# A change to a kernel

A Trainium2 kernel in Tile for eight cores. Each change is traced through the code before it is run; then its result is given, and at the end why.

## The inputs

From the reference program:

~~~python
D_MODEL = 1024
BATCH = 1
SEQ = 256
DEPTH = 2
CTX_LEN = 256
GRID_W = 64
MIX_WIDTH = D_MODEL
ATTN_HEAD_DIM = 64
ATTN_HEADS = MIX_WIDTH // (2 * ATTN_HEAD_DIM)
ATTN_KV_HEADS = ATTN_HEADS // 4
ATTN_GROUP = ATTN_HEADS // ATTN_KV_HEADS
ATTN_WIDTH = ATTN_HEADS * ATTN_HEAD_DIM
KV_WIDTH = ATTN_KV_HEADS * ATTN_HEAD_DIM
WINDOW = 128
BLOCK = 128
ROPE_BASE = 10000.0
RET_HEADS = 4
RET_WIDTH = MIX_WIDTH - ATTN_WIDTH
RET_V_DIM = RET_WIDTH // RET_HEADS
RET_QK_DIM = RET_V_DIM // 2
RET_QK_WIDTH = RET_HEADS * RET_QK_DIM
CHUNK = 128
IN_WIDTH = ATTN_WIDTH + 2 * KV_WIDTH + 2 * RET_QK_WIDTH + 2 * RET_WIDTH
D_FF = 256 * ((8 * D_MODEL // 3 + 255) // 256)
FFN_RESIDUAL = 0.5
N_MOD = 9
RMS_EPS = 1e-6
GN_EPS = 1e-5
NEG_INF = -1e30
kernel_name = 'hybrid_swa_retention_macaron_dit'
_drawn_inputs = setup_float32
def setup_float32(seed: int = 0) -> dict:
    key = jax.random.key(0)
    ks = jax.random.split(key, 18)
    nrm = jax.random.normal
    f32 = jnp.float32
    base_logit = jnp.log(2.0 ** (5.0 + jnp.arange(RET_HEADS, dtype=f32)) - 1.0)
    return {
        'x': nrm(ks[0], (BATCH, SEQ, D_MODEL), f32),
        'c': nrm(ks[1], (BATCH, D_MODEL), f32),
        'ctx': nrm(ks[2], (BATCH, CTX_LEN, D_MODEL), f32),
        'c_ctx': nrm(ks[3], (D_MODEL,), f32),
        'ada_w': nrm(ks[4], (DEPTH, D_MODEL, N_MOD * D_MODEL), f32) * (0.5 * D_MODEL ** -0.5),
        'ada_b': nrm(ks[5], (DEPTH, N_MOD * D_MODEL), f32) * 0.01,
        'norm_pre': 1.0 + 0.05 * nrm(ks[6], (DEPTH, 3, D_MODEL), f32),
        'norm_post': 1.0 + 0.05 * nrm(ks[7], (DEPTH, 3, D_MODEL), f32),
        'ffn1_wi': nrm(ks[8], (DEPTH, D_MODEL, 2 * D_FF), f32) * D_MODEL ** -0.5,
        'ffn1_wo': nrm(ks[9], (DEPTH, D_FF, D_MODEL), f32) * D_FF ** -0.5,
        'ffn2_wi': nrm(ks[10], (DEPTH, D_MODEL, 2 * D_FF), f32) * D_MODEL ** -0.5,
        'ffn2_wo': nrm(ks[11], (DEPTH, D_FF, D_MODEL), f32) * D_FF ** -0.5,
        'w_in': nrm(ks[12], (DEPTH, D_MODEL, IN_WIDTH), f32) * D_MODEL ** -0.5,
        'w_out': nrm(ks[13], (DEPTH, MIX_WIDTH, D_MODEL), f32) * MIX_WIDTH ** -0.5,
        'attn_sink': 0.5 * nrm(ks[14], (DEPTH, ATTN_HEADS), f32),
        'ret_decay_fwd': base_logit + 0.05 * nrm(ks[15], (DEPTH, RET_HEADS), f32),
        'ret_decay_bwd': base_logit + 0.05 * nrm(ks[16], (DEPTH, RET_HEADS), f32),
        'ret_gn': 1.0 + 0.05 * nrm(ks[17], (DEPTH, RET_WIDTH), f32),
    }
def setup_float32(seed=0):
    import zlib
    import numpy as np
    out = dict(_drawn_inputs(seed))
    spreads = {}
    factors = {}
    for name, (base, spread) in spreads.items():
        noise = np.random.default_rng([zlib.crc32(name.encode()), seed]).standard_normal(out[name].shape)
        drawn = base * np.exp(spread * noise) if base else spread * noise
        out[name] = jnp.asarray(drawn.astype(out[name].dtype))
    for name, factor in factors.items():
        out[name] = (out[name] * factor).astype(out[name].dtype)
    return out
def setup_inputs():
    return {k: jnp.asarray(v).astype(jnp.bfloat16) for k, v in setup_float32(0).items()}
~~~

## The kernel

This version passes the check below. Parts that the changes do not touch are left out, as marked.

~~~python
import numpy as np
from collections import deque
from math import inf
import concourse.bass as bass
from concourse import mybir
BF = mybir.dt.bfloat16
F32 = mybir.dt.float32
ALU = mybir.AluOpType
ACT = mybir.ActivationFunctionType
AX = mybir.AxisListType
G = [list(range(8))]
SH = ("core_a", "core_b", "hbm")
D = 1024
FF = 2816
FS = FF // 8
NPS, NST = 5, 2
FT = [(0, 128), (128, 128), (256, 96)]
LOOK = [0.2, 0.04]
class Plan:
    def __init__(self, slots):
        self.free = {"P": 0.0, "A": 0.0, "D": 0.0, "C": 0.0, "N": 0.0}
        self.slots = {k: [0.0] * n for k, n in slots.items()}
        self.held = {}
        self.ev = {}
        self.tasks = []
        self.warm = None
        self.cols = deque(maxlen=60)
        self.log = []
        self.rank = {}
        self.n = 0
    def add(self, gen, rank=0):
        self.tasks.append([gen, None, rank, self.n])
        self.n += 1
        self.step(self.tasks[-1], None)
    def step(self, t, val):
        try:
            t[1] = t[0].send(val)
        except StopIteration:
            self.tasks.remove(t)
    def bank(self, key):
        return "%s%d" % self.held[key]
    def rel(self, key, time):
        kind, i = self.held.pop(key)
        self.slots[kind][i] = time
    def run(self):
        while self.tasks:
            best = None
            cand = []
            for t in self.tasks:
                r = t[1]
                if r[0] == "W":
                    if r[1] in self.ev:
                        best = (-1, -1, 0, 0, t)
                        break
                    continue
                e, cost, ready = r[:3]
                prio = r[3] if len(r) > 3 else 0
                start = max(ready, self.free[e])
                for kind, key in (r[4] if len(r) > 4 else ()):
                    start = max(start, min(self.slots[kind]))
                if start == inf:
                    continue
                b = (start, prio, self.rank.get(t[2], t[2]), t[3], t)
                cand.append(b)
                if best is None or b[:4] < best[:4]:
                    best = b
            if best is not None and best[4][1][0] != "W":
                e = best[4][1][0]
                best = min((b for b in cand if b[4][1][0] == e),
                           key=lambda b: (b[0], b[1], b[2], b[3]))
            if best is not None and best[4][1][0] == "P" and self.warm and self.free["P"] > 1.0:
                gap = best[0] - self.free["P"]
                t0 = best[0] - 3.0
                need = 3400 - sum(c * min(1.0, (t - t0) / d) for t, d, c in self.cols if t > t0)
                cw = 0.215 if self.free["P"] < 6.5 else 0.135
                n = min(int(need / 256) + 1, int(0.9 * gap / cw))
                if n <= 0 and need > 600 and best[0] > 7:
                    n = 1
                if n > 0 and need > 0:
                    for _ in range(n):
                        self.warm()
                        self.free["P"] += cw
                        self.cols.append((self.free["P"], cw, 256))
                    continue
            assert best is not None, [(t[1], t[3]) for t in self.tasks]
            t = best[4]
            r = t[1]
            if r[0] == "W":
                self.step(t, self.ev[r[1]])
                continue
            end = best[0] + r[1]
            self.free[r[0]] = end
            if r[0] == "P":
                self.cols.append((end, r[1], r[1] * 1900 if r[1] > .21 else 60))
            for kind, key in (r[4] if len(r) > 4 else ()):
                i = self.slots[kind].index(min(self.slots[kind]))
                self.slots[kind][i] = inf
                self.held[key] = (kind, i)
            if r[0] == "C":
                self.log.append(round(best[0], 1))
            self.step(t, end)
RK = {(0, 0): (2, 3, 0, 1), (0, 1): (1, 2, 3, 0), (0, 2): (1, 0, 3, 2),
      (1, 0): (1, 0, 3, 2), (1, 1): (3, 1, 0, 2), (1, 2): (1, 3, 2, 0)}
LOADED = {(0, 1): 0, (0, "m"): 0, (0, 2): 39, (1, "a"): 64.5, (1, 1): 69.5, (1, "m"): 88, (1, 2): 95}
GR = {(0, 1): ((0,), (1,), (2,)), (0, 2): ((0, 1), (2,)),
      (1, 1): ((0,), (1,), (2,)), (1, 2): ((2,), (0, 1))}
PR = {"wi": 4, "wo": 0, "proj": 4, "projc": 2, "silu": 1, "gate": 0}
def input_shard_spec():
    return {
        "ffn1_wo": (None, SH, None),
        "ffn2_wo": (None, SH, None),
    }
def _tables():
# ... lines 114 to 133 left out
    q = np.arange(128)
    m0 = np.where(q[None, :] > q[:, None], -1e30, 0.0)
    m1 = np.where(q[:, None] > q[None, :], -1e30, 0.0)
    cb = np.concatenate([np.eye(128), perm, np.full((128, 128), 1.0 / 1024),
                         np.full((128, 128), 1.0 / 128), m0, m1], axis=1).astype(bf)
# ... lines 139 to 142 left out
    cv[0:64, 1, 64:192] = (np.eye(128) - 1.0 / 128)[64:128]
    return cb, cf, cv.reshape(128, 384).astype(bf)
def kernel(tc, ins, outs):
    nc = tc.nc
    V, S, PE, PL, SP = nc.vector, nc.scalar, nc.tensor, nc.gpsimd, nc.sync
    out = outs[0]
    from contextlib import ExitStack
    with ExitStack() as es:
        es.enter_context(nc.allow_low_precision(reason="bf16 storage of fp32-accumulated values"))
        es.enter_context(nc.allow_non_contiguous_dma(reason="small vectors"))
        cp = es.enter_context(tc.sbuf_pool(name="const", bufs=1))
        wp = es.enter_context(tc.sbuf_pool(name="wts", bufs=1))
        xp = es.enter_context(tc.sbuf_pool(name="xch", bufs=1))
        sp = es.enter_context(tc.sbuf_pool(name="work", bufs=3))
        pp = es.enter_context(tc.psum_pool(name="ps", bufs=1))
        pst = es.enter_context(tc.psum_pool(name="pst", bufs=1))
        pwm = es.enter_context(tc.psum_pool(name="pwm", bufs=1))
        S.preload_act_table_set("natural_log_exp_and_others")
        pid = SP.partition_id()
        pid2 = pid // 2
# ... lines 163 to 170 left out
        recv = [xp.tile([128, 8, 128], BF, name=f"recv{s}") for s in range(4)]
        uall = [xp.tile([128, 8, 128], BF, name=f"uall{s}") for s in range(4)]
        ypb = [xp.tile([128, 8, 128], BF, name=f"ypb{s}") for s in range(4)]
        ub = [xp.tile([128, 128], BF, name=f"ub{s}") for s in range(4)]
        ma = [xp.tile([128, 8, 4], F32, name="ma0"), xp.tile([128, 8, 6], F32, name="ma1"), xp.tile([128, 8, 8], F32, name="ma2"),
              xp.tile([128, 8, 18], F32, name="ma3")]
        ml = [xp.tile([128, 4], F32, name="ml0"), xp.tile([128, 6], F32, name="ml1"), xp.tile([128, 8], F32, name="ml2"),
              xp.tile([128, 18], F32, name="ml3")]
        cvec = cp.tile([16, 128], BF, name="cvec")
        S.dma_start(out=cvec[0:8, :], in_=ins["c"].rearrange("o (k p) -> (o k) p", p=128))
        S.dma_start(out=cvec[8:16, :], in_=ins["c_ctx"].rearrange("(k p) -> k p", p=128))
        cb = cp.tile([128, 6, 128], BF, name="cb")
        S.dma_start(out=cb[:], in_=cbd[:].rearrange("p (a b) -> p a b", b=128))
        nvec = cp.tile([96, 128], BF, name="nvec")
# ... lines 185 to 188 left out
        GRP = [(0, 0, 2), (0, 2048, 3), (0, 5120, 4), (1, 0, 9)]
        acol = [0, 256, 640, 0]
        adab_t = [cp.tile([n, 128], BF, name=f"adab{g}") for g, (_, _, n) in enumerate(GRP)]
        arow = [0, 2, 5, 9]
        adaw = {}
        W = {}
        flow = []
        depth = [3]
        def load(out, in_):
            ins_ = SP.dma_start(out=out, in_=in_).ins
            if len(flow) >= depth[0]:
                tc.add_manual_dep(ins_, flow[-depth[0]].name, mybir.DependencyInfo(
                    mybir.DependencyClass.Sync, mybir.DependencyReason.DATA), reason="bounded load depth")
            flow.append(ins_)
        def load_ada(g):
            l, c0, n = GRP[g]
            if l not in adaw:
                adaw[l] = wp.tile([128, 8, 1152], BF, name=f"adaw{l}", tag="ada", bufs=2)
            o = acol[g]
            src = ins["ada_w"][l].rearrange("(k p) n -> p k n", p=128)
            ks = 2 if g == 3 else 4
            for k in range(0, 8, ks):
                load(out=adaw[l][:, k:k + ks, o:o + n * 128], in_=src[:, k:k + ks, bass.ds(pid * (n * 128) + c0, n * 128)])
            load(out=adab_t[g][:],
                 in_=ins["ada_b"][l, bass.ds(pid * (n * 128) + c0, n * 128)].rearrange("(j p) -> j p", p=128))
        def load_wi(l, f):
            wi = wp.tile([128, 8, 2, FS], BF, name=f"wi{l}{f}", tag="wi", bufs=2)
            src = ins[f"ffn{f}_wi"][l].rearrange("(k p) (g n) -> p k g n", p=128, g=2)
            for kh in range(2):
                for g in range(2):
                    load(out=wi[:, kh * 4:kh * 4 + 4, g, :],
                         in_=src[:, kh * 4:kh * 4 + 4, g, bass.ds(pid * FS, FS)])
            W[(l, f)] = [wi, None]
        def load_wo(l, f):
            wo = wp.tile([128, 3, D], BF, name=f"wo{l}{f}", tag="wo", bufs=2)
            for j, (o, n) in enumerate(FT):
                load(out=wo[0:n, j, :], in_=ins[f"ffn{f}_wo"][l][o:o + n, :])
            W[(l, f)][1] = wo
        def load_ffn(l, f):
            load_wi(l, f)
            load_wo(l, f)
        def load_mix(l):
            wm = wp.tile([128, 8, 8, 64], BF, name=f"wm{l}")
            src = ins["w_in"][l].rearrange("(k p) n -> p k n", p=128)
            offs = [pid * 64, pid2 * 64 + 768, pid4 * 64 + 512, pid2 * 64 + 1024,
                    pid4 * 64 + 640, pidx * 64 + 1280, pid * 64 + 1280, pid * 64 + 1792]
            for c, o in enumerate(offs):
                load(out=wm[:, :, c, :], in_=src[:, :, bass.ds(o, 64)])
            wo = wp.tile([128, D], BF, name=f"wmo{l}")
            load(out=wo[0:64, :], in_=ins["w_out"][l][bass.ds(pid * 64, 64), :])
            load(out=wo[64:128, :], in_=ins["w_out"][l][bass.ds(pid * 64 + 512, 64), :])
            W[(l, "m")] = (wm, wo)
        load_ada(0)
        xin = cp.tile([64, D], BF, name="xin")
# ... lines 243 to 249 left out
        cv = cp.tile([128, 2, 192], BF, name="cv")
        load(cv[:], cvd[:].rearrange("p (a b) -> p a b", b=192))
        cf = cp.tile([128, 2, 256], F32, name="cf")
# ... lines 253 to 261 left out
        rd = cp.tile([128, 2, 2], BF, name="rd")
        sk = cp.tile([128, 2], BF, name="sk")
        gn = cp.tile([128, 2], BF, name="gn")
        def load_head():
            for j, nm in enumerate(("ret_decay_fwd", "ret_decay_bwd")):
                S.dma_start(out=rd[:, :, j:j + 1], in_=ins[nm][:, bass.ds(apid2, 1)].partition_broadcast(128))
            S.dma_start(out=sk[:].unsqueeze(2), in_=ins["attn_sink"][:, bass.ds(apid, 1)].partition_broadcast(128))
            S.dma_start(out=gn[64:128, :], in_=ins["ret_gn"][:, bass.ds(apid * 64, 64)].rearrange("l p -> p l"))
        NSEM = 49
        cc = es.enter_context(tc.collective(
            replica_groups=G, sems=NSEM,
            shared_outs=[t[:] for t in (*recv, *uall, *ma)]))
        semi = iter(cc.sems)
        def gather(dst, src):
            rv = next(semi)
            n = cc.remote_dma_broadcast_einops(dst[:], src, remote_sem=rv, repeat="R p f -> S p R f")
            cc.wait_inc(rv, n, acquire=[dst[:]])
        def a2a(s):
            rv = next(semi)
            n = cc.remote_dma_broadcast_einops(recv[s][:], ypb[s][:], remote_sem=rv, rearrange="R p S f -> S p R f")
            cc.wait_inc(rv, n, acquire=[recv[s][:]])
        ET = mybir.EngineType
        es.enter_context(tc.manual_schedule(engines={ET.PE, ET.Activation, ET.DVE, ET.Pool}))
        plan = Plan({"ps": NPS, "st": NST})
        X, Y1 = 0.2, 0.13
        wps = pwm.tile([128, 256], F32, name="wps")
        def warm():
            PE.matmul(wps[:], lhsT=ident, rhs=cb[:, 0:2, :].rearrange("p a b -> p (a b)"), start=True, stop=True)
        plan.warm = warm
        def Dc(n):
            return 0.07 + n / 960
        def Ac(n):
            return 0.1 + n / 1250
        def Pc(n):
            return n * 0.066
        eps6 = cp.tile([128, 1], F32, name="eps6")
        V.memset(eps6[:], 1e-6)
        eps5 = cp.tile([128, 1], F32, name="eps5")
        V.memset(eps5[:], 1e-5)
        iot = cp.tile([128, 256], F32, name="iot")
        PL.iota(iot[:], pattern=[[1, 256]], base=0, channel_multiplier=-1, allow_small_or_imprecise_dtypes=True)
        cvt = cp.tile([128, 16], F32, name="cvt")
        pv = pp.tile([128, 16], BF, name="pv", tag="ps0")
        PE.transpose(pv[:], cvec[:], ident[0:16, 0:16])
        V.tensor_copy(out=cvt[:], in_=pv[:])
        ct = cp.tile([128, 8, 2], BF, name="ct")
        th = sp.tile([128, 16], F32, name="th")
        S.activation(th[:], cvt[:], ACT.Exp, scale=-1.0)
        V.tensor_scalar(th[:], th[:], 1.0, None, ALU.add)
        V.reciprocal(th[:], th[:])
        V.tensor_tensor(ct[:].rearrange("p k s -> p s k"), cvt[:].rearrange("p (s k) -> p s k", s=2),
                        th[:].rearrange("p (s k) -> p s k", s=2), ALU.mult)
        hp = cp.tile([128, 4, 8, 16], F32, name="h")
        vt = cp.tile([128, 96], F32, name="vt")
        npre, npost = vt[:, 0:48], vt[:, 48:96]
        h = [hp[:, s] for s in range(4)]
        def load_tokens():
            pn = pp.tile([128, 96], BF, name="pn", tag="ps1")
            PE.transpose(pn[:], nvec[:], ident[0:96, 0:96])
            V.tensor_copy(out=vt[:], in_=pn[:])
            pt = pp.tile([128, 8, 64], BF, name="pt", tag="ps2")
            for k in range(8):
                PE.transpose(pt[:, k, :], xin[:, k * 128:(k + 1) * 128], ident[0:64, 0:64])
            for s in (2, 3, 0, 1):
                (V.tensor_copy if s >= 2 else S.copy)(hp[:, s], pt[:].rearrange("p k (s t) -> p s k t", s=4)[:, s])
        MODV = {}
        MOD = {}
        abt = cp.tile([128, 18], F32, name="abt")
        def mod_in(l, i):
            A = cp.tile([128, 2, 8], F32, name=f"A{l}{i}")
            o = l * 24 + i * 8
            V.scalar_tensor_tensor(A[:], MODV[(l, 3 * i + 1)], 1.0,
                                   npre[:, o:o + 8].unsqueeze(1).to_broadcast([128, 2, 8]), ALU.add, ALU.mult)
            MOD[(l, i, "A")] = A
            MOD[(l, i, "B")] = MODV[(l, 3 * i)]
        def mod_out(l, i):
            GP = cp.tile([128, 2, 8], F32, name=f"GP{l}{i}")
            o = l * 24 + i * 8
            V.scalar_tensor_tensor(GP[:], MODV[(l, 3 * i + 2)], 1.0 if i == 1 else 0.5,
                                   npost[:, o:o + 8].unsqueeze(1).to_broadcast([128, 2, 8]), ALU.mult, ALU.mult)
            MOD[(l, i, "G")] = GP
        def ada(g, t0):
# ... lines 344 to 350 left out
            pa = pst.tile([128, 16], BF, name="pa", tag=plan.bank(f"pa{g}"))
# ... lines 352 to 356 left out
            for j in range(n):
                e = yield ("P", .2, t0, 0, [("st", f"pm{g}")] if j == 0 else [])
                if j == 0:
                    pm = pst.tile([128, n, 2], F32, name="pm", tag=plan.bank(f"pm{g}"))
# ... lines 361 to 369 left out
            if g == 0:
                e2 = yield ("P", .6, 0.0)
                load_tokens()
                e2 = yield ("D", .6, e2 + X)
                plan.ev["h"] = e2
            e = yield ("N", 0, e + 1.8)
            v = ma[g][:].rearrange("p r n -> p (r n)").rearrange("p (m k s) -> p m s k", k=8, s=2)
# ... lines 377 to 382 left out
                (mod_in if kd == "i" else mod_out)(ll, i)
                plan.ev[(kd, ll, i)] = e
        def bc(ap):
            return ap.unsqueeze(2).to_broadcast([128, 8, 16])
        def rstd(src, e, key, t, g, e0, ps=None):
            sq = sp.tile([128, 8, 16], BF, name="sq", bufs=4)
            e = yield ("A", Ac(128), e)
            S.activation(sq[:], src, ACT.Square)
            own = ps is None
            et = 0
            if own and g is not None:
                et = yield ("D", Dc(128), e0)
                V.tensor_tensor(t[:], src, g, ALU.mult)
            e = yield ("P", .2, e + X, 0, [("st", key)] if own else [])
            if own:
                ps = pst.tile([128, 16], F32, name="stat", tag=plan.bank(key))[:]
            for k in range(8):
                PE.matmul(ps, lhsT=ones_d, rhs=sq[:, k, :], start=(k == 0), stop=(k == 7))
            r = sp.tile([128, 16], F32, name="rstd", bufs=4)
            if own:
                e = yield ("A", .4, e + X)
                S.activation(r[:], ps, ACT.Ln, bias=eps6[:])
                S.activation(r[:], r[:], ACT.Exp, scale=-0.5)
                plan.rel(key, e)
            else:
                e = yield ("A", .16, e + X)
                S.activation(r[:], ps, ACT.Ln, bias=eps6[:])
                et = yield ("D", Dc(128), e + X)
                V.tensor_tensor(t[:], src, g, ALU.mult)
                plan.rel(key, et)
                e = yield ("A", .11, e + .15)
                S.activation(r[:], r[:], ACT.Exp, scale=-0.5)
            return r[:].unsqueeze(1).to_broadcast([128, 8, 16]), e, et
        def first(s, e):
            t = sp.tile([128, 8, 16], F32, name="t2", bufs=4)
            r, e, _ = yield from rstd(h[s], e + X, f"h{s}", t, None, 0)
            e = yield ("D", Dc(128), e + X)
            V.tensor_tensor(t[:], h[s], r, ALU.mult)
            e0 = yield ("W", ("i", 0, 0))
            e = yield ("D", Dc(128), max(e, e0) + Y1)
            V.tensor_tensor(t[:], t[:], bc(MOD[(0, 0, "A")][:, s // 2]), ALU.mult)
            e = yield ("D", Dc(128), e + Y1)
            V.tensor_tensor(ub[s][:].rearrange("p (k t) -> p k t", k=8), t[:], bc(MOD[(0, 0, "B")][:, s // 2]), ALU.add)
            e = yield ("C", .75, e + X)
            gather(uall[s], ub[s][:])
            return e + 1.2
        def pre(l, i, s, e):
            e0 = yield ("W", ("i", l, i))
            e = max(e, e0 + Y1)
            t = sp.tile([128, 8, 16], F32, name="t2", bufs=4)
            r, e1, e = yield from rstd(h[s], e + X, f"h{s}", t, bc(MOD[(l, i, "A")][:, s // 2]), e + Y1)
            e = yield ("D", Dc(128), max(e1 + X, e + Y1))
            V.tensor_tensor(t[:], t[:], r, ALU.mult)
            e = yield ("D", Dc(128), e + Y1)
            V.tensor_tensor(ub[s][:].rearrange("p (k t) -> p k t", k=8), t[:], bc(MOD[(l, i, "B")][:, s // 2]), ALU.add)
            e = yield ("C", .75, e + X)
            gather(uall[s], ub[s][:])
            return e + 1.2
        def post(l, i, s, e):
            e0 = yield ("W", ("o", l, i))
            e = max(e, e0 + Y1)
            e = yield ("P", Pc(8), e, 0, [("st", f"y{s}")])
            yt = pst.tile([128, 9, 16], F32, name="y", tag=plan.bank(f"y{s}"))
            y = yt[:, 0:8, :]
            for r in range(8):
                PE.matmul(y, lhsT=ident, rhs=recv[s][:, r, :], start=(r == 0), stop=(r == 7))
            t = sp.tile([128, 8, 16], F32, name="t1", bufs=4)
            ey = e
            r, e1, e = yield from rstd(y, e + X, f"y{s}", t, bc(MOD[(l, i, "G")][:, s // 2]), ey + X, yt[:, 8, :])
            e = yield ("D", Dc(128), max(e1 + X, e + Y1))
            V.tensor_tensor(t[:], t[:], r, ALU.mult)
            e = yield ("D", Dc(128), e + Y1)
            dst = ub[s][:].rearrange("p (t k) -> p k t", k=8) if (l, i) == (1, 2) else h[s]
            V.tensor_tensor(dst, h[s], t[:], ALU.add)
            return e
        def uv(s):
            return uall[s][:].rearrange("p r (k t) -> p k r t", k=8)
        def evac(s, m0, mn, ps, e, key):
            o = ypb[s][:].rearrange("p r (k t) -> p k r t", k=8)[:, m0:m0 + mn]
            i = ps[:].rearrange("p k (r t) -> p k r t", r=8)
            eng = "A" if plan.free["A"] < plan.free["D"] + .1 else "D"
            e = yield (eng, (Ac if eng == "A" else Dc)(mn * 128), e + X)
            if eng == "A":
                S.copy(o, i)
            else:
                V.tensor_copy(out=o, in_=i)
            plan.rel(f"yp{s}{m0}", e)
            plan.ev[key + (m0,)] = e
        def project_out(s, rows, e, key):
            m0 = 0
            for mn in (4, 2, 2):
                e1 = yield ("P", Pc(mn * len(rows)), e, PR["wo"], [("ps", f"yp{s}{m0}")])
                ps = pp.tile([128, mn, 128], F32, name="yps", tag=plan.bank(f"yp{s}{m0}"))
                for m in range(mn):
                    for j, (w, rh) in enumerate(rows):
                        PE.matmul(ps[:, m, :], lhsT=w[:, (m0 + m) * 128:(m0 + m + 1) * 128], rhs=rh,
                                  start=(j == 0), stop=(j == len(rows) - 1))
                plan.add(evac(s, m0, mn, ps, e1, key), s)
                m0 += mn
            e = 0
            for m0 in (0, 4, 6):
                e1 = yield ("W", key + (m0,))
                e = max(e, e1)
            e = yield ("C", .75, e + X)
            a2a(s)
            return e + 1.2
        def silu(s, gi, ps, n, nt, g, e, key):
            tt = sp.tile([128, nt, 128], F32, name=f"tt{nt}")
            N = nt * 128
            e = yield ("A", 3 * Ac(N) + 2 * Y1, e + X, PR["silu"])
            S.activation(tt[0:n], ps[0:n, 0], ACT.Exp, scale=-1.0)
            S.activation(tt[0:n], tt[0:n], ACT.Ln, bias=1.0)
            S.activation(tt[0:n], tt[0:n], ACT.Exp, scale=-1.0)
            e = yield ("D", Dc(N), e + X, PR["silu"])
            V.tensor_tensor(tt[0:n], tt[0:n], ps[0:n, 0], ALU.mult)
            e = yield ("D", Dc(N), e + Y1, PR["silu"])
            V.tensor_tensor(g[0:n], tt[0:n], ps[0:n, 1], ALU.mult)
            plan.rel(f"ab{s}{gi}", e)
            plan.ev[key + (gi,)] = e + X
        def ffn_in(l, f, s, e):
            wi, wo = W[(l, f)]
            u = uv(s)
            rows = []
            key = ("ffn", l, f, s)
            e = max(e, LOADED[(l, f)])
            for gi, tiles in enumerate(GR[(l, f)]):
                n = FT[tiles[0]][1]
                nt = len(tiles)
                ps = None
                for ti, j in enumerate(tiles):
                    e1 = yield ("P", Pc(16), e, PR["wi"], [("ps", f"ab{s}{gi}")] if ti == 0 else [])
                    if ti == 0:
                        ps = pp.tile([128, 2, nt, 128], F32, name="abps", tag=plan.bank(f"ab{s}{gi}"))
                    for gg in range(2):
                        o = FT[j][0]
                        for k in range(8):
                            PE.matmul(ps[0:n, gg, ti, :].rearrange("p (r t) -> p r t", r=8), lhsT=wi[:, k, gg, o:o + n],
                                      rhs=u[:, k], start=(k == 0), stop=(k == 7))
                g = sp.tile([128, nt, 128], BF, name=f"g{nt}", bufs=6)
                plan.add(silu(s, gi, ps, n, nt, g, e1, key), s)
                rows += [(wo[0:n, j, :], g[0:n, ti, :]) for ti, j in enumerate(tiles)]
            e = 0
            for gi in range(len(GR[(l, f)])):
                e1 = yield ("W", key + (gi,))
                e = max(e, e1)
            return rows, e
        lg = cp.tile([128, 4], F32, name="lg")
        nsk = cp.tile([128, 2], F32, name="nsk")
        skf = cp.tile([128, 2], F32, name="skf")
        gnf = cp.tile([128, 2], F32, name="gnf")
        DT = {}
        def tables(t0):
# ... lines 535 to 537 left out
            la = sp.tile([128, 4], F32, name="la")
            rdf = sp.tile([128, 4], F32, name="rdf")
            e = yield ("D", .2, e, 3)
            V.tensor_copy(out=rdf[:], in_=rd[:].rearrange("p l j -> p (l j)"))
            V.tensor_scalar(la[:], rdf[:], -1.0, None, ALU.mult)
            V.tensor_tensor(la[:], la[:], rdf[:], ALU.min)
            e = yield ("A", .3, e + X, 3)
            S.activation(la[:], la[:], ACT.Exp)
            S.activation(la[:], la[:], ACT.Ln, bias=1.0)
            e = yield ("D", .6, e + X, 3)
            V.tensor_scalar(rdf[:], rdf[:], 0.0, None, ALU.min)
            V.tensor_tensor(lg[:], rdf[:], la[:], ALU.subtract)
            V.tensor_scalar(nsk[:], sk[:], -1.0, None, ALU.mult)
            V.tensor_copy(out=skf[:], in_=sk[:])
            V.tensor_copy(out=gnf[64:128], in_=gn[64:128])
# ... lines 553 to 555 left out
        def decay(l, e):
            dt_ = cp.tile([128, 4, 256], BF, name=f"dt{l}")
            DT[l] = dt_
            lf, lb = lg[:, 2 * l:2 * l + 1], lg[:, 2 * l + 1:2 * l + 2]
            nlb = cp.tile([128, 1], F32, name=f"nlb{l}")
            e = yield ("D", .1, e + Y1, 3)
            V.tensor_scalar(nlb[:], lb, -1.0, None, ALU.mult)
            for lt in range(2):
                bf_ = cp.tile([128, 1], F32, name=f"bf{l}{lt}")
                bb_ = cp.tile([128, 1], F32, name=f"bb{l}{lt}")
# ... lines 566 to 568 left out
                a = sp.tile([128, 256], F32, name="da")
                b = sp.tile([128, 256], F32, name="db")
# ... lines 571 to 578 left out
            for st in range(2):
                a = sp.tile([128, 256], F32, name="da")
                b = sp.tile([128, 256], F32, name="db")
# ... lines 582 to 595 left out
        MX = [{"QK": xp.tile([128, 4, 2, 128], BF, name=f"QK{l}"), "V": xp.tile([128, 4, 192], BF, name=f"Vs{l}"),
               "g": xp.tile([128, 512], F32, name=f"sg{l}")} for l in range(2)]
        def gates(l, s, vt_, e):
            sg = MX[l]["g"]
            c = slice(s * 128, s * 128 + 128)
            e = yield ("A", Ac(128), e + Y1, PR["gate"])
            S.activation(sg[hh, c], vt_[hh, 1, :], ACT.Exp, scale=-1.0)
            e = yield ("A", Ac(128), e + Y1, PR["gate"])
            S.activation(sg[hh, c], sg[hh, c], ACT.Ln, bias=1.0)
            e = yield ("A", Ac(128), e + Y1, PR["gate"])
            S.activation(sg[hh, c], sg[hh, c], ACT.Exp, scale=-1.0)
            e = yield ("D", Dc(128), e + X, PR["gate"])
            V.scalar_tensor_tensor(sg[hh, c], sg[hh, c], gnf[hh, l:l + 1], vt_[hh, 1, :], ALU.mult, ALU.mult)
            plan.ev[("g", l, s)] = e
        def proj(l, s, e):
# ... lines 611 to 613 left out
            full = s < 2 or l == 0
            pr = PR["proj"] if full else PR["projc"]
            c = slice(s * 128, s * 128 + 128)
            QK, Vs = MX[l]["QK"], MX[l]["V"]
            def cols(ps, j, c0):
                for k in range(8):
                    PE.matmul(ps[:, j, :].rearrange("p (r t) -> p r t", r=8), lhsT=wmf[:, k, c0:c0 + 128], rhs=u[:, k],
                              start=(k == 0), stop=(k == 7))
            e = max(e, LOADED[(l, "m")])
            eq = yield ("P", Pc(8), e, pr, [("ps", f"pj{s}")])
            ps = pp.tile([128, 2, 128], F32, name="pj", tag=plan.bank(f"pj{s}"))
            cols(ps, 1, 128)
            if full:
                eq = yield ("P", Pc(8), e, pr)
                cols(ps, 0, 0)
            plan.add(keys(l, s, ps, eq, full), s)
            e1 = yield ("P", Pc(8), e, pr, [("ps", f"pk{s}")])
            pg = pp.tile([128, 2, 128], F32, name="pk", tag=plan.bank(f"pk{s}"))
            cols(pg, 0, 256)
            e1 = yield ("P", Pc(8), e, pr)
            cols(pg, 1, 384)
            vt_ = sp.tile([128, 2, 128], BF, name="vtt", bufs=4)
            e2 = yield ("A", Ac(256), e1 + X)
            S.copy(vt_[:], pg[:])
            plan.rel(f"pk{s}", e2)
            if full:
                plan.add(gates(l, s, vt_, e2), rank=s)
            e3 = yield ("P", .25, e2 + X, 0, [("ps", f"pvv{s}")])
            pv_ = pp.tile([128, 192], F32, name="pvv", tag=plan.bank(f"pvv{s}"))
            PE.matmul(pv_[:], lhsT=vt_[:, 0, :], rhs=cv[:, 0, :], start=True, stop=False)
            PE.matmul(pv_[:], lhsT=vt_[0:64, 1, :], rhs=cv[0:64, 1, :], start=False, stop=True)
            eng = "A" if plan.free["A"] < plan.free["D"] + .1 else "D"
            e4 = yield (eng, Ac(192) if eng == "A" else Dc(192), e3 + X)
            if eng == "A":
                S.copy(Vs[:, s, :], pv_[:])
            else:
                V.tensor_copy(out=Vs[:, s, :], in_=pv_[:])
            plan.rel(f"pvv{s}", e4)
            plan.ev[("kv", l, s)] = e4 + X
        def keys(l, s, ps, e, full):
            QK = MX[l]["QK"]
            c = slice(s * 128, s * 128 + 128)
            if s >= 2:
                n = 1 if full else 0
                eng = "A" if plan.free["A"] < plan.free["D"] + .1 else "D"
                e = yield (eng, (Ac if eng == "A" else Dc)(n * 128 + 128), e + X)
                o, i = (QK[:, s], ps[:]) if full else (QK[:, s, 1, :], ps[:, 1, :])
                if eng == "A":
                    S.copy(o, i)
                else:
                    V.tensor_copy(out=o, in_=i)
                plan.rel(f"pj{s}", e)
                plan.ev[("qk", l, s)] = e + X
                return
            qb = sp.tile([128, 2, 128], BF, name="qb")
            ec = yield ("A", Ac(256), e + X)
            S.copy(qb[:], ps[:])
            plan.rel(f"pj{s}", ec)
            e = yield ("P", .2, ec + X, 0, [("ps", f"pw{s}")])
            pw = pp.tile([128, 2, 128], F32, name="pw", tag=plan.bank(f"pw{s}"))
            PE.matmul(pw[:], lhsT=perm, rhs=qb[:], start=True, stop=True)
            t1 = sp.tile([128, 2, 128], F32, name="ra")
            t2 = sp.tile([128, 2, 128], F32, name="rb")
            yield ("D", Dc(256), ec + X)
            V.tensor_tensor(t1[:], qb[:], cf[:, 0:1, c].to_broadcast([128, 2, 128]), ALU.mult)
            e = yield ("D", Dc(256), e + X)
            V.tensor_tensor(t2[:], pw[:], cf[:, 1:2, c].to_broadcast([128, 2, 128]), ALU.mult)
            plan.rel(f"pw{s}", e)
            e = yield ("D", Dc(256), e + Y1)
            V.tensor_tensor(QK[:, s], t1[:], t2[:], ALU.add)
            plan.ev[("qk", l, s)] = e + X
        def retn(l, s, e, mixT):
# ... lines 686 to 688 left out
            k0 = st0 * 128
            e = yield ("P", Pc(nst), e, 0, [("ps", f"sr{s}")])
            sr = pp.tile([128, nst, 128], F32, name="sr", tag=plan.bank(f"sr{s}"))
            for st in range(nst):
# ... lines 693 to 695 left out
            SD = sp.tile([128, 4, 128], BF, name="SD")
            e0 = yield ("W", ("dt", l))
            e = yield ("D", Dc(nst * 128), max(e + X, e0 + Y1))
            V.tensor_tensor(SD[:, 0:nst, :], sr[:], DT[l][:, 0:nst, q0:q0 + 128], ALU.mult)
            plan.rel(f"sr{s}", e)
            for s2 in (range(4) if s < 2 else (2, 3)):
                e0 = yield ("W", ("kv", l, s2))
                e = max(e, e0 - X)
            e = yield ("P", Pc(nst), e + X, 0, [("ps", f"dd{s}")])
            dd = pp.tile([128, 128], F32, name="dd", tag=plan.bank(f"dd{s}"))
            for st in range(nst):
                PE.matmul(dd[:], lhsT=Vs[:, st0 + st, 64:192], rhs=SD[:, st, :], start=(st == 0), stop=(st == nst - 1))
            ds = sp.tile([128, 128], BF, name="dsq")
            e = yield ("A", Ac(128), e + X)
            S.activation(ds[:], dd[:], ACT.Square)
            e = yield ("P", Pc(1), e + X, 0, [("ps", f"pq{s}")])
            pq = pp.tile([128, 128], F32, name="gv", tag=plan.bank(f"pq{s}"))
            PE.matmul(pq[:], lhsT=ones_h, rhs=ds[:], start=True, stop=True)
            rs = sp.tile([128, 128], F32, name="rs")
            e = yield ("A", .55, e + X)
            S.activation(rs[hh], pq[hh], ACT.Ln, bias=eps5[hh])
            plan.rel(f"pq{s}", e)
            S.activation(rs[hh], rs[hh], ACT.Exp, scale=-0.5)
            e = yield ("D", Dc(128), e + X)
            V.tensor_tensor(rs[hh], rs[hh], dd[hh], ALU.mult)
            plan.rel(f"dd{s}", e)
            e0 = yield ("W", ("g", l, s))
            e = yield ("D", Dc(128), max(e, e0) + Y1)
            V.tensor_tensor(mixT[hh, :], rs[hh], sg[hh, c], ALU.mult)
            plan.ev[("ret", l, s)] = e + X
        def norm(l, s, mx, e):
# ... lines 727 to 732 left out
            rb = sp.tile([128, 64], BF, name="rb64")
            e = yield ("D", .12, e + Y1)
            V.tensor_copy(out=rb[:], in_=mx[:, 2:3].to_broadcast([128, 64]))
            e = yield ("P", Pc(1), e + X, 0, [("ps", f"rb{s}")])
            pr = pp.tile([64, 128], F32, name="prb", tag=plan.bank(f"rb{s}"))
            PE.matmul(pr[:], lhsT=rb[:], rhs=ident, start=True, stop=True)
            eng = "A" if plan.free["A"] < plan.free["D"] + .1 else "D"
            e = yield (eng, .2, e + X)
            rbs = sp.tile([64, 128], F32, name="rbs")
            (S.copy if eng == "A" else V.tensor_copy)(rbs[:], pr[:])
            plan.rel(f"rb{s}", e)
            plan.ev[("rb", l, s)] = (rbs, e)
        def ptcopy(l, s, hf, PT, PTs, e):
            eng = "A" if plan.free["A"] < plan.free["D"] + .1 else "D"
            e = yield (eng, Ac(256) if eng == "A" else .2, e + X)
            if eng == "A":
                S.copy(PTs[:, hf * 2:hf * 2 + 2, :], PT[:])
            else:
                V.tensor_copy(out=PTs[:, hf * 2:hf * 2 + 2, :], in_=PT[:])
            plan.rel(f"PT{s}{hf}", e)
            plan.ev[("pt", l, s, hf)] = e + X
        def mix(l, s, e):
# ... lines 755 to 762 left out
            mixT = sp.tile([128, 128], BF, name="mixT")
            ek = e
            e = yield ("P", Pc(nst + 1), ek, 0, [("ps", f"sc{s}")])
            sc = pp.tile([128, nk], F32, name="sc", tag=plan.bank(f"sc{s}"))
            PE.matmul(sc[:].rearrange("p (a b) -> p a b", b=128), lhsT=QK[0:64, s, 0, :], rhs=QK[0:64, st0:st0 + nst, 1, :],
# ... lines 768 to 772 left out
            mx = sp.tile([128, 4], F32, name="mx")
            e = yield ("D", Dc(nk), e + X)
            V.tensor_reduce(out=mx[:, 0:1], in_=sc[:], axis=AX.X, op=ALU.max)
            e = yield ("D", .13, e + Y1)
            V.tensor_scalar(mx[:, 1:2], mx[:, 0:1], -0.125, nsk[:, l:l + 1], ALU.mult, ALU.min)
            P = sp.tile([128, 512], BF, name="P")
            em = e
# ... lines 780 to 783 left out
            PTs = sp.tile([128, 4, 128], BF, name="PTs")
            for hf in range(nst // 2):
                e1 = yield ("P", Pc(2), e + X, 0, [("ps", f"PT{s}{hf}")])
                PT = pp.tile([128, 2, 128], BF, name="PT", tag=plan.bank(f"PT{s}{hf}"))
                for st in range(2):
                    PE.transpose(PT[:, st, :], P[:, (hf * 2 + st) * 128:(hf * 2 + st + 1) * 128], ident)
                plan.add(ptcopy(l, s, hf, PT, PTs, e1), s)
            e = 0
            for hf in range(nst // 2):
                e0 = yield ("W", ("pt", l, s, hf))
                e = max(e, e0)
            for s2 in (range(4) if s < 2 else (2, 3)):
                e0 = yield ("W", ("kv", l, s2))
                e = max(e, e0)
            e = yield ("P", Pc(nst) + .1, e, 0, [("ps", f"O{s}")])
            O = pp.tile([64, 128], F32, name="O", tag=plan.bank(f"O{s}"))
            for st in range(nst):
                PE.matmul(O[:], lhsT=Vs[:, st0 + st, 0:64], rhs=PTs[:, st, :], start=(st == 0), stop=(st == nst - 1))
            rbs, e0 = yield ("W", ("rb", l, s))
            e = yield ("D", Dc(128), max(e, e0) + X)
            V.tensor_tensor(mixT[0:64, :], O[:], rbs[:], ALU.mult)
            plan.rel(f"O{s}", e)
            e0 = yield ("W", ("ret", l, s))
            return [(wmo[:], mixT[:])], max(e0, e + X)
        def finish_out(s, e):
            e = yield ("C", .75, e + X)
            gather(uall[s], ub[s][:])
            e += 1.2
            u = uall[s][:].rearrange("p r (t k) -> p k (r t)", k=8)
            for hf in range(2):
                e1 = yield ("P", .3, e, 0, [("ps", f"po{s}{hf}")])
                po = pp.tile([128, 4, 128], F32, name="po", tag=plan.bank(f"po{s}{hf}"))
                for k in range(4):
                    PE.matmul(po[:, k, :], lhsT=u[:, hf * 4 + k], rhs=ident, start=True, stop=True)
                plan.add(store(s, hf, po, e1), s)
        def store(s, hf, po, e):
            ob = sp.tile([128, 512], BF, name="ob", bufs=4)
            e = yield ("D" if hf == 0 else "A", Dc(512) if hf == 0 else Ac(512), e + X)
            (V.tensor_copy if hf == 0 else S.copy)(ob[:], po[:].rearrange("p k n -> p (k n)"))
            plan.rel(f"po{s}{hf}", e)
            ov = out[0][s * 128:(s + 1) * 128, :]
            (SP if hf == 0 else S).dma_start(out=ov[:, hf * 512:hf * 512 + 512], in_=ob[:])
        def stage(l, i, s):
            plan.rank[s] = RK[(l, i)][s]
        def stream(s):
            e = yield ("W", "h")
            e = yield from first(s, e)
            for l in range(2):
# ... lines 832 to 836 left out
                stage(l, 1, s)
                yield from proj(l, s, e)
                if l == 1 and s >= 2:
                    return
                rows, e = yield from mix(l, s, e)
                e = yield from project_out(s, rows, e, ("yp", l, 1, s))
# ... lines 843 to 863 left out
~~~

## The check

Each version is built for the chip and then run in the instruction-level simulator with its race detector on. The run must end, and the outputs must be finite and agree with the reference within bounds. A version can fail by a data race, a semaphore race, a deadlock, NaN or inf, wrong values, a read of memory that it has not written, or a refusal by the build. The simulator fills memory that was never written with NaN and refuses most reads of bytes that still belong to an earlier tile. Tile gives a tile its slot at its first write; tiles of one tag take their slots in the order in which the code first writes them, while other ready work may be reordered; a deadlock over slots is found when the kernel is built. The race detector takes semaphore waits and drains, with what follows from them, as order. Queue order serves between TensorE's matmuls and transposes, except in the row-tile case below; on another engine it does not order a compute instruction's write after an earlier compute instruction's read, whatever the distance. It also counts as data races, when nothing orders them, two engines on one PSUM bank and 32-partition quadrant, reads included; two matmuls from different row tiles of one tiling mode into one bank and quadrant; and two Pool instructions in which different Q7 cores both read or both write the same 16 partitions, the cores being counted from each operand's start partition. A wait on an engine's compute instruction covers its earlier compute instructions. Most reads of SBUF or PSUM bytes last written under another tensor's name are refused, padding included.

## Change 1, to the kernel above

~~~diff
--- before.py
+++ after.py
@@ -15,7 +15,6 @@
 FS = FF // 8
 NPS, NST = 5, 2
 FT = [(0, 128), (128, 128), (256, 96)]
-LOOK = [0.2, 0.04]
 class Plan:
     def __init__(self, slots):
         self.free = {"P": 0.0, "A": 0.0, "D": 0.0, "C": 0.0, "N": 0.0}
@@ -66,8 +65,10 @@
                     best = b
             if best is not None and best[4][1][0] != "W":
                 e = best[4][1][0]
-                best = min((b for b in cand if b[4][1][0] == e),
-                           key=lambda b: (b[0], b[1], b[2], b[3]))
+                end = best[0] + best[4][1][1]
+                urgent = [b for b in cand if b[4][1][0] == e and b[1] < best[1] and b[0] < min(end, best[0] + LW[0])]
+                if urgent:
+                    best = min(urgent, key=lambda b: b[:4])
             if best is not None and best[4][1][0] == "P" and self.warm and self.free["P"] > 1.0:
                 gap = best[0] - self.free["P"]
                 t0 = best[0] - 3.0
@@ -99,12 +100,13 @@
             if r[0] == "C":
                 self.log.append(round(best[0], 1))
             self.step(t, end)
-RK = {(0, 0): (2, 3, 0, 1), (0, 1): (1, 2, 3, 0), (0, 2): (1, 0, 3, 2),
-      (1, 0): (1, 0, 3, 2), (1, 1): (3, 1, 0, 2), (1, 2): (1, 3, 2, 0)}
+RK = {(0, 0): (3, 2, 1, 0), (0, 1): (2, 1, 0, 3), (0, 2): (1, 0, 2, 3),
+      (1, 0): (0, 1, 2, 3), (1, 1): (2, 0, 3, 1), (1, 2): (0, 2, 3, 1)}
 LOADED = {(0, 1): 0, (0, "m"): 0, (0, 2): 39, (1, "a"): 64.5, (1, 1): 69.5, (1, "m"): 88, (1, 2): 95}
-GR = {(0, 1): ((0,), (1,), (2,)), (0, 2): ((0, 1), (2,)),
-      (1, 1): ((0,), (1,), (2,)), (1, 2): ((2,), (0, 1))}
-PR = {"wi": 4, "wo": 0, "proj": 4, "projc": 2, "silu": 1, "gate": 0}
+GR = {(0, 1): ((0,), (1,), (2,)), (0, 2): ((0,), (1,), (2,)),
+      (1, 1): ((0, 1), (2,)), (1, 2): ((2,), (0, 1))}
+LW = [0]
+PR = {"wi": 1, "wo": 1, "proj": 4, "projc": 1, "silu": 0.5, "gate": 1}
 def input_shard_spec():
     return {
         "ffn1_wo": (None, SH, None),
@@ -153,7 +155,7 @@
         cp = es.enter_context(tc.sbuf_pool(name="const", bufs=1))
         wp = es.enter_context(tc.sbuf_pool(name="wts", bufs=1))
         xp = es.enter_context(tc.sbuf_pool(name="xch", bufs=1))
-        sp = es.enter_context(tc.sbuf_pool(name="work", bufs=3))
+        sp = es.enter_context(tc.sbuf_pool(name="work", bufs=4))
         pp = es.enter_context(tc.psum_pool(name="ps", bufs=1))
         pst = es.enter_context(tc.psum_pool(name="pst", bufs=1))
         pwm = es.enter_context(tc.psum_pool(name="pwm", bufs=1))
@@ -288,6 +290,10 @@
         def warm():
             PE.matmul(wps[:], lhsT=ident, rhs=cb[:, 0:2, :].rearrange("p a b -> p (a b)"), start=True, stop=True)
         plan.warm = warm
+        def lat(t):
+            return 1.2 if t < 110 else 0.85
+        def Ap(n):
+            return 0.06 + n / 1220
         def Dc(n):
             return 0.07 + n / 960
         def Ac(n):
@@ -386,7 +392,7 @@
             return ap.unsqueeze(2).to_broadcast([128, 8, 16])
         def rstd(src, e, key, t, g, e0, ps=None):
             sq = sp.tile([128, 8, 16], BF, name="sq", bufs=4)
-            e = yield ("A", Ac(128), e)
+            e = yield ("A", Ac(128) if ps is None else Ap(128), e)
             S.activation(sq[:], src, ACT.Square)
             own = ps is None
             et = 0
@@ -425,7 +431,7 @@
             V.tensor_tensor(ub[s][:].rearrange("p (k t) -> p k t", k=8), t[:], bc(MOD[(0, 0, "B")][:, s // 2]), ALU.add)
             e = yield ("C", .75, e + X)
             gather(uall[s], ub[s][:])
-            return e + 1.2
+            return e + lat(e)
         def pre(l, i, s, e):
             e0 = yield ("W", ("i", l, i))
             e = max(e, e0 + Y1)
@@ -437,7 +443,7 @@
             V.tensor_tensor(ub[s][:].rearrange("p (k t) -> p k t", k=8), t[:], bc(MOD[(l, i, "B")][:, s // 2]), ALU.add)
             e = yield ("C", .75, e + X)
             gather(uall[s], ub[s][:])
-            return e + 1.2
+            return e + lat(e)
         def post(l, i, s, e):
             e0 = yield ("W", ("o", l, i))
             e = max(e, e0 + Y1)
@@ -461,7 +467,7 @@
             o = ypb[s][:].rearrange("p r (k t) -> p k r t", k=8)[:, m0:m0 + mn]
             i = ps[:].rearrange("p k (r t) -> p k r t", r=8)
             eng = "A" if plan.free["A"] < plan.free["D"] + .1 else "D"
-            e = yield (eng, (Ac if eng == "A" else Dc)(mn * 128), e + X)
+            e = yield (eng, (Ap if eng == "A" else Dc)(mn * 128), e + X)
             if eng == "A":
                 S.copy(o, i)
             else:
@@ -485,9 +491,9 @@
                 e = max(e, e1)
             e = yield ("C", .75, e + X)
             a2a(s)
-            return e + 1.2
+            return e + lat(e)
         def silu(s, gi, ps, n, nt, g, e, key):
-            tt = sp.tile([128, nt, 128], F32, name=f"tt{nt}")
+            tt = sp.tile([128, nt, 128], F32, name=f"tt{nt}", bufs=6 if nt == 1 else 4)
             N = nt * 128
             e = yield ("A", 3 * Ac(N) + 2 * Y1, e + X, PR["silu"])
             S.activation(tt[0:n], ps[0:n, 0], ACT.Exp, scale=-1.0)
@@ -510,15 +516,15 @@
                 nt = len(tiles)
                 ps = None
                 for ti, j in enumerate(tiles):
-                    e1 = yield ("P", Pc(16), e, PR["wi"], [("ps", f"ab{s}{gi}")] if ti == 0 else [])
-                    if ti == 0:
-                        ps = pp.tile([128, 2, nt, 128], F32, name="abps", tag=plan.bank(f"ab{s}{gi}"))
                     for gg in range(2):
+                        e1 = yield ("P", Pc(8), e, PR["wi"], [("ps", f"ab{s}{gi}")] if ti + gg == 0 else [])
+                        if ti + gg == 0:
+                            ps = pp.tile([128, 2, nt, 128], F32, name="abps", tag=plan.bank(f"ab{s}{gi}"))
                         o = FT[j][0]
                         for k in range(8):
                             PE.matmul(ps[0:n, gg, ti, :].rearrange("p (r t) -> p r t", r=8), lhsT=wi[:, k, gg, o:o + n],
                                       rhs=u[:, k], start=(k == 0), stop=(k == 7))
-                g = sp.tile([128, nt, 128], BF, name=f"g{nt}", bufs=6)
+                g = sp.tile([128, nt, 128], BF, name=f"g{nt}", bufs=12 if nt == 1 else 6)
                 plan.add(silu(s, gi, ps, n, nt, g, e1, key), s)
                 rows += [(wo[0:n, j, :], g[0:n, ti, :]) for ti, j in enumerate(tiles)]
             e = 0
@@ -633,7 +639,7 @@
             e1 = yield ("P", Pc(8), e, pr)
             cols(pg, 1, 384)
             vt_ = sp.tile([128, 2, 128], BF, name="vtt", bufs=4)
-            e2 = yield ("A", Ac(256), e1 + X)
+            e2 = yield ("A", Ap(256), e1 + X)
             S.copy(vt_[:], pg[:])
             plan.rel(f"pk{s}", e2)
             if full:
@@ -643,7 +649,7 @@
             PE.matmul(pv_[:], lhsT=vt_[:, 0, :], rhs=cv[:, 0, :], start=True, stop=False)
             PE.matmul(pv_[:], lhsT=vt_[0:64, 1, :], rhs=cv[0:64, 1, :], start=False, stop=True)
             eng = "A" if plan.free["A"] < plan.free["D"] + .1 else "D"
-            e4 = yield (eng, Ac(192) if eng == "A" else Dc(192), e3 + X)
+            e4 = yield (eng, Ap(192) if eng == "A" else Dc(192), e3 + X)
             if eng == "A":
                 S.copy(Vs[:, s, :], pv_[:])
             else:
@@ -656,7 +662,7 @@
             if s >= 2:
                 n = 1 if full else 0
                 eng = "A" if plan.free["A"] < plan.free["D"] + .1 else "D"
-                e = yield (eng, (Ac if eng == "A" else Dc)(n * 128 + 128), e + X)
+                e = yield (eng, (Ap if eng == "A" else Dc)(n * 128 + 128), e + X)
                 o, i = (QK[:, s], ps[:]) if full else (QK[:, s, 1, :], ps[:, 1, :])
                 if eng == "A":
                     S.copy(o, i)
@@ -666,7 +672,7 @@
                 plan.ev[("qk", l, s)] = e + X
                 return
             qb = sp.tile([128, 2, 128], BF, name="qb")
-            ec = yield ("A", Ac(256), e + X)
+            ec = yield ("A", Ap(256), e + X)
             S.copy(qb[:], ps[:])
             plan.rel(f"pj{s}", ec)
             e = yield ("P", .2, ec + X, 0, [("ps", f"pw{s}")])
@@ -706,7 +712,7 @@
             for st in range(nst):
                 PE.matmul(dd[:], lhsT=Vs[:, st0 + st, 64:192], rhs=SD[:, st, :], start=(st == 0), stop=(st == nst - 1))
             ds = sp.tile([128, 128], BF, name="dsq")
-            e = yield ("A", Ac(128), e + X)
+            e = yield ("A", Ap(128), e + X)
             S.activation(ds[:], dd[:], ACT.Square)
             e = yield ("P", Pc(1), e + X, 0, [("ps", f"pq{s}")])
             pq = pp.tile([128, 128], F32, name="gv", tag=plan.bank(f"pq{s}"))
@@ -744,7 +750,7 @@
             plan.ev[("rb", l, s)] = (rbs, e)
         def ptcopy(l, s, hf, PT, PTs, e):
             eng = "A" if plan.free["A"] < plan.free["D"] + .1 else "D"
-            e = yield (eng, Ac(256) if eng == "A" else .2, e + X)
+            e = yield (eng, Ap(256) if eng == "A" else .2, e + X)
             if eng == "A":
                 S.copy(PTs[:, hf * 2:hf * 2 + 2, :], PT[:])
             else:
@@ -808,7 +814,7 @@
         def finish_out(s, e):
             e = yield ("C", .75, e + X)
             gather(uall[s], ub[s][:])
-            e += 1.2
+            e += lat(e)
             u = uall[s][:].rearrange("p r (t k) -> p k (r t)", k=8)
             for hf in range(2):
                 e1 = yield ("P", .3, e, 0, [("ps", f"po{s}{hf}")])
~~~

### Trace

1. The diff in order.
- `LOOK` goes; `LW = [0]` arrives.
- `run` replaces its re-selection by an `urgent` list.
- New `RK`, `GR` and `PR` change issue order and the grouping of FFN tiles.
- The `work` pool default goes from bufs 3 to 4.
- `lat` and `Ap` are added; they return time estimates only, in `rstd`, `evac`, `proj`, `keys`, `retn`, `ptcopy` and the three exchanges.
- `tt{nt}` gets 6 or 4 buffers, and `g{nt}` gets 12 or 6.
- `ffn_in` yields once per `gg` (8 matmuls) instead of once per tile (16), and claims its bank at `ti + gg == 0`.

2. Names. `LW` is a module global read only when `run` executes, after the module is loaded. `LOOK` has no reader in the printed lines, and the printed `Plan` class is whole. `lat` and `Ap` stand in the kernel body before `plan.run` could step any generator. `PR["silu"] = 0.5` mixes with ints in tuple comparison, which is legal. The end of `stream` and the run setup are left out, so a reader of `LOOK` there cannot be excluded.

3. Does the new selection choose a wrong task? The condition is `b[0] < min(end, best[0] + LW[0])` with `LW[0] = 0`, so `b[0] < best[0]`. But `best` is the minimum over `cand` by (start, prio, rank, n), so no candidate starts earlier and `urgent` is always empty. The old line took the minimum by the same key over the same engine, which is `best` again. The rule is therefore equivalent; only the costs, ranks and priorities move the order.

4. The split in `ffn_in`. Trip ti=0, gg=0: the yield names `("ps", "ab00")`; `run` sets `held` before `step`, then `plan.bank("ab00")` gives the tag and the tile is made. Eight matmuls write `ps[0:n, 0, 0, :]` with start at k=0 and stop at k=7. Trip gg=1: the list is empty, `ps` exists, and eight matmuls write `ps[0:n, 1, 0, :]`. For nt=2, the trips ti=1 use the same tile, 2·2·128·4 = 2048 bytes, exactly one bank.

Does the second start flag spoil the first half? The Trainium skill's PSUM page says the first matmul of a group clears written-bits over the bank and not data. Group gg=0 has already stopped when gg=1 starts, and nothing adds to it again. Other streams may interleave between the two yields, but they write other banks, since the slot is `inf` until `rel`. The contraction covers all 128 partitions, so there is no second row tile.

5. Does `silu` start early? `plan.add(silu(..., e1, key), s)` stands after both inner loops, so every matmul of the bank is emitted and `e1` is the last one's end. Tile orders the reads behind the writes. `plan.rel` follows the last DVE read of the bank, so its next owner is emitted after it. No two engines meet in the bank unordered.

6. Regrouping. `GR[(0,2)]` gives tiles 0, 1, 2 singly with n = 128, 128, 96. `GR[(1,1)]` gives (0,1) with n=128, then (2) with n=96. No pair mixes 128 and 96, so `g[0:n]` and `tt[0:n]` are written in full before being read. `rows` pairs `wo[0:n, j, :]`, loaded over those n rows, with `g[0:n, ti, :]`. The waits loop over `len(GR[(l, f)])`, matching the events `key + (gi,)`.

7. Could SBUF slots deadlock? `g1`: at most three live per stream, four streams, 12 in all, against 12 buffers; `g2`: at most four against 6. `tt1`: each live `silu` holds one of five PSUM banks until its last DVE operation, so at most 5 against 6. `tt2`: one per stream, 4 against 4. The default buffers rise from 3 to 4, one for each stream, for `SD`, `P`, `PTs`, `mixT`, `mx`, `rs` and `rbs`. Each stream uses one at a time, so the growth removes slot pressure.

8. Could PSUM banks deadlock in the plan? `retn` holds `dd{s}` while asking for `pq{s}`; `mix` holds `O{s}` while waiting for `rb`, for which `norm` needs a bank. Four O banks alone leave one for `rb`. Five banks held only by dd and O together, each holder still waiting for `pq` or `rb`, would stall, tripping `assert best is not None`. The order of times decides this and parts of those generators are left out, so it remains possible, with no printed line that forces it. In the FFN no holder asks for another bank: `silu` and `evac` need only A and D.

9. SBUF space, in bytes per partition.
- `wts`: ada 36864, wi 22528, wo 12288, wm 16384, wmo 4096; 92160.
- `xch`: recv, uall and ypb 24576, ub 1024, ma 1152, ml about 192, MX 11264; 38208.
- `const`, visible tiles with small ones rounded to 32: about 17056 (cb 1536, xin 2048, cf 2048, dt 4096, h 2048, iot 1024, adab 1024 and small ones).
- `work`, default tiles: th 64, la and rdf 64, da and db 2048, qb 512, ra and rb 2048, SD 1024, dsq 256, rs 512, rb64 128, rbs 512, mixT 256, mx 32, P and PTs 2048; 9504, times 4 is 38016.
- `work`, explicit: t2 2048, sq 1024, rstd 256, t1 2048, tt1 3072, tt2 4096, g1 3072, g2 3072, vtt 2048, ob 4096; 24832. Pool 62848.

The sum is 210272. The Trainium skill's SBUF page gives about 208 KiB usable. That leaves about 2,500 bytes. Tiles in left-out lines could use it; another 1 KiB work tile at four buffers would exceed it. The printed tiles fit.

10. Exchanges. Reordering `C` tasks changes the order in which `next(semi)` is drawn, but every core executes the same plan, so the numbers agree, and the count of exchanges is unchanged against 49. A new gather into `uall[s]` follows this core's `recv[s]` wait. That needs every peer's a2a, and each peer's a2a follows by data from its reads of `uall[s]`. A new a2a into `recv[s]` likewise follows all peers' gathers, each sent after that peer's `post` read `recv[s]`. Neither argument uses the order between streams, so the new `RK` does not open a race.

11. Weighing. No certain fault is found. The remaining risks are the space margin of about 2,500 bytes with unseen tiles, then a bank stall in the plan under the new order. The riskiest new access is the `gg=1` matmul group in a bank held across a yield; it closes because the slot stays `inf` until `plan.rel` and because gg=0 has stopped. The forecast is a pass, with a build refusal as the main alternative.

Verdict before the run: it passes the check (chance of passing: 82 in 100).

### Result

The version passed the check.

## Why change 1 passed

A near version deadlocked:

~~~text
concourse.bass_interp.DeadlockException: Deadlock detected!
Tile wi12_230 (needed by I-231, InstDMACopy from kernel.py::200) is waiting for a slot of tag 'wi' of pool 'wts' (bufs=2); all of that tag's slots are held by wi02_194, wi11_209.
Tile g1_2193 (needed by I-2266, InstTensorTensor from kernel.py::505) is waiting for a slot of tag 'g1' (without tag= or offset=, a tile's tag is its name) of pool 'work' (bufs=6); all of that tag's slots are held by g1_1826, g1_1925, g1_1956, g1_2020, g1_2134, g1_2163.
Tile yps_2279 (needed by I-2280, InstMatmult from kernel.py::484) is waiting for a slot of tag 'ps1' of pool 'ps' (bufs=1); all of that tag's slots are held by abps_2165.
[cut]
~~~

From that version to this one:

~~~diff
--- before.py
+++ after.py
@@ -156,5 +156,5 @@
         wp = es.enter_context(tc.sbuf_pool(name="wts", bufs=1))
         xp = es.enter_context(tc.sbuf_pool(name="xch", bufs=1))
-        sp = es.enter_context(tc.sbuf_pool(name="work", bufs=3))
+        sp = es.enter_context(tc.sbuf_pool(name="work", bufs=4))
         pp = es.enter_context(tc.psum_pool(name="ps", bufs=1))
         pst = es.enter_context(tc.psum_pool(name="pst", bufs=1))
@@ -494,5 +494,5 @@
             return e + lat(e)
         def silu(s, gi, ps, n, nt, g, e, key):
-            tt = sp.tile([128, nt, 128], F32, name=f"tt{nt}")
+            tt = sp.tile([128, nt, 128], F32, name=f"tt{nt}", bufs=6 if nt == 1 else 4)
             N = nt * 128
             e = yield ("A", 3 * Ac(N) + 2 * Y1, e + X, PR["silu"])
@@ -525,5 +525,5 @@
                             PE.matmul(ps[0:n, gg, ti, :].rearrange("p (r t) -> p r t", r=8), lhsT=wi[:, k, gg, o:o + n],
                                       rhs=u[:, k], start=(k == 0), stop=(k == 7))
-                g = sp.tile([128, nt, 128], BF, name=f"g{nt}", bufs=6)
+                g = sp.tile([128, nt, 128], BF, name=f"g{nt}", bufs=12 if nt == 1 else 6)
                 plan.add(silu(s, gi, ps, n, nt, g, e1, key), s)
                 rows += [(wo[0:n, j, :], g[0:n, ti, :]) for ti, j in enumerate(tiles)]
~~~

The place most likely to break is the pool slots of `g1`. `Plan` accounts for PSUM slots only, while the engines in `manual_schedule` keep the emitted order. The new `GR[(0, 2)]` gives each stream three single tiles where it had one, so four streams can hold 12 `g1` tiles. `bufs=12 if nt == 1 else 6` covers them all: if each stream runs `ffn_in` and then `project_out`, as the mixer does in the printed lines of `stream` (its FFN lines are left out), it starts its next `ffn_in` only after its `project_out` matmuls are emitted, so emission order never needs a thirteenth slot.

The near version had `bufs=6`. Its message shows six `g1` tiles holding every slot and `g1_2193`, written by I-2266, waiting. I-2280 waits for tag `ps1`, held by `abps_2165`. Likely I-2266, or work behind it, is what would free `abps_2165`, while the held `g1` tiles need `project_out` matmuls at or behind I-2280: a cycle. `wi12_230` waiting while `wi02_194` is held is likely a consequence; it likely places the jam in the second FFN of layer 0.

The old kernel also had `bufs=6`. There `GR[(0, 2)]` needed only four `g1`. For `(0, 1)`, likely `PR["wo"]` 0 against `PR["wi"]` 4 and the old order kept enough tiles draining.

The rule, from the message and code: slots must cover the tiles live in emission order wherever the readers that would free a slot are held, on engines that keep the emitted order, behind the waiting write or work that needs it. Raising the `g` count alone is not run.

On a chip. No chip run of this version is shown, and a pass in the simulator leaves that open.

The trace in hindsight. Step 7 decided it: three `g1` per stream, four streams, 12 against 12.

False, without effect on the outcome: step 1, "the three exchanges"; `lat` stands at four places, in `first`, `pre`, `project_out` and `finish_out`. Step 3, "only the costs, ranks and priorities move the order"; the extra yield per `gg` and the new `GR` move it too.

Step 9's sums recount: 210272 bytes, about 2,500 left. Unseen tiles were a guess there; the pass settles that they fit. It also settles the doubts of step 2 (a reader of `LOOK`) and step 8 (a bank stall in the plan) for this order, both of which rested on left-out lines.

To carry over. When a change regroups tiles or reorders work on manually scheduled engines, count the tiles of each SBUF tag live across all streams until their readers are emitted, and compare with `bufs`, since a planner such as this one tracks PSUM banks only.
